# A change to a kernel

A Trainium2 kernel in raw Bass. Each change is traced through the code before it is run; then its result is given, and at the end why.

## The inputs

From the reference program:

~~~python
D_MODEL = 1024
BATCH = 1
SEQ = 1024
DEPTH = 1
GDN_HEADS = 8
GDN_HEAD_DIM = 128
GDN_WIDTH = GDN_HEADS * GDN_HEAD_DIM
GDN_CHUNK = 64
CONV_K = 5
DIL_GROUPS = ((128, 1), (512, 4), (2048, 16))
DIL_N_GROUPS = 3
DIL_HEADS_PER_GROUP = 4
DIL_HEADS = DIL_N_GROUPS * DIL_HEADS_PER_GROUP
DIL_HEAD_DIM = 128
DIL_WIDTH = DIL_HEADS * DIL_HEAD_DIM
DIL_OUT_WIDTH = DIL_HEADS_PER_GROUP * DIL_HEAD_DIM
DIL_BLOCK = 64
REL_BUCKETS = 32
REL_MAX_DIST = 1024
D_FF = 4 * D_MODEL
EPS = 1e-6
NEG = -1e30
C_QA = 0
C_KA = C_QA + GDN_WIDTH
C_VA = C_KA + GDN_WIDTH
C_ZA = C_VA + GDN_WIDTH
C_AF = C_ZA + GDN_WIDTH
C_AB = C_AF + GDN_HEADS
C_BF = C_AB + GDN_HEADS
C_BB = C_BF + GDN_HEADS
C_QB = C_BB + GDN_HEADS
C_KB = C_QB + DIL_WIDTH
C_VB = C_KB + DIL_WIDTH
C_GA = C_VB + DIL_WIDTH
C_GB = C_GA + D_MODEL
IN_COLS = C_GB + D_MODEL
CHUNK = 64
N_META = 16
D_MIX = D_MODEL
D_LRU = D_MIX // 2
D_ATT = D_MIX - D_LRU
N_ATT_HEADS = 4
ATT_VDIM = D_ATT // N_ATT_HEADS
N_LRU_BLOCKS = 8
def setup_inputs(seed=0):
    out = dict(first_inputs(seed))
    for name, value in second_inputs(seed + 1).items():
        if name != "x":
            out[name + "_2"] = value
    return out
def setup_inputs(seed=0):
    import zlib
    import numpy as np
    out = dict(_drawn_inputs(seed))
    spreads = {}
    factors = {}
    for name, (base, spread) in spreads.items():
        noise = np.random.default_rng([zlib.crc32(name.encode()), seed]).standard_normal(out[name].shape)
        drawn = base * np.exp(spread * noise) if base else spread * noise
        out[name] = __import__('jax').numpy.asarray(drawn.astype(out[name].dtype))
    for name, factor in factors.items():
        out[name] = (out[name] * factor).astype(out[name].dtype)
    return out
~~~

## The kernel

This version passes the check below. Parts that the changes do not touch are left out, as marked.

~~~python
from contextlib import ExitStack
import numpy as np
import concourse.bass as bass
from concourse import mybir
ALU = mybir.AluOpType
ACT = mybir.ActivationFunctionType
AX = mybir.AxisListType
F32 = mybir.dt.float32
F32R = mybir.dt.float32r
U8 = mybir.dt.uint8
P = 128
S = 1024
T = 1040
KT = 8
# ... lines 15 to 18 left out
SLOT = 2048
NAR = 52304
# ... lines 21 to 23 left out
    def __init__(self, nc, ctx, name, keys, step=1):
        self.sem = ctx.enter_context(nc.semaphore(name))
        self.name, self.step = name, step
        self.keys = list(keys)
        self.value = {k: step * (i + 1) for i, k in enumerate(self.keys)}
        self.n = 0
    def tick(self, key):
        assert self.n < len(self.keys) and self.keys[self.n] == key, (self.name, key, self.keys[self.n:self.n + 1])
        self.n += 1
        return self.sem, self.step
# ... lines 34 to 39 left out
    def tick(self):
        self.n += 1
        return self.sem, 1
# ... lines 43 to 46 left out
        self.do, self.seen = do, {}
    def wait_ge(self, flow, key):
        v = flow.at(key)
        if v > self.seen.get(flow.name, 0):
            self.seen[flow.name] = v
            self.do.wait_ge(flow.sem, v)
def merged(*threads):
    live = [[k, n, 0, a, b] for k, n, a, b in threads]
    order = []
    while live:
        t = min(live, key=lambda t: t[3] + (t[4] - t[3]) * (t[2] + 1) / t[1])
        order.append(t[0])
        t[2] += 1
        if t[2] == t[1]:
            live.remove(t)
    return order
def walk(order, make):
    live = {}
    for key in order:
        if key not in live:
            live[key] = make(key)
        next(live[key], None)
    for g in live.values():
        for _ in g:
            pass
def idle(n):
    for _ in range(n):
        yield
def bc(ap, *shape):
    return ap.to_broadcast(list(shape))
def view(v, shape):
    if len(shape) == 2:
        v = v.rearrange("p (a b) -> p a b", a=shape[0])
    if len(shape) == 3:
        v = v.rearrange("p (a b c) -> p a b c", a=shape[0], b=shape[1])
    return v
def program(nc, x, wst, wab, cwt, vecs, gate, relb, meta, lam, lruw, cst, onehot, rope, msk, out):
# ... lines 84 to 90 stand in the diff
                    if off:
                        c2.enter_context(nc.sbuf_tensor(f"b{off}_{n}", [P, off], F32))
                    wins[off, n] = c2.enter_context(nc.sbuf_tensor(f"r{off}_{n}", [P, n], F32R))
        ar = ctx.enter_context(nc.sbuf_tensor("ar", [P, NAR], F32))
        mk = ctx.enter_context(nc.sbuf_tensor("mk", [P, 7, 512], U8))
        ps = ctx.enter_context(nc.psum_tensor("ps", [P, 4096], F32))
        sc_g = nc.dram_tensor("sc_g", [16, 2, 512], F32, kind="Internal").ap()
        sc_o = nc.dram_tensor("sc_o", [8, P, 1024], F32, kind="Internal").ap()
# ... lines 99 to 102 left out
        def flow(name, keys, step=1):
            return Flow(nc, ctx, name, keys, step)
        def A(off, *shape):
            return view(ar[:, off:off + int(np.prod(shape))], shape)
        def R_(off, *shape):
            return view(wins[off, int(np.prod(shape))][:, :], shape)
        def bank(i, n=512):
            return ps[:, 512 * i:512 * i + n]
# ... lines 111 to 116 left out
        def stage_ends(en, name, k, left=False):
            if not left:
                stage_left(en, name, k)
            for other in ended:
# ... lines 121 to 129 stand in the diff
            sp.do.dma_start(place, wst[n]).then_inc(*f.tick(n))
        hT = A(0, KT, S)
        C0 = 16384
        ident, Um, Lm, MkF, MkB, ones = [A(C0 + 128 * i, 128) for i in range(6)]
        gates0 = C0 + 768
        gt = {n: A(gates0 + 128 * i, 8, 16) for i, n in enumerate(["g", "beta", "ngc", "gc", "egl", "dec", "negc", "egc"])}
        V0 = gates0 + 1024
# ... lines 137 to 140 left out
        R = 18432
# ... lines 142 to 270 left out
        ssq, ssk, sso, nk = [[A(o + 256 + 16 * j + 8 * i, 8) for i in range(2)] for j in range(4)]
# ... lines 272 to 316 left out
        fin_mm = flow("fin_mm", fins)
# ... lines 318 to 322 left out
        NPREP, NINV, NSCAN, NFIN = 16, 22, 3, 4
        plan = [merged((("prep", 0), 2 * NPREP, 0.0, 1.0), (("gates",), 14, 0.0, 0.9), (("bias",), 13, 0.3, 1.0))]
        for s in range(16):
            h, part = divmod(s, 2)
            threads = [(("inv", h, part), NINV, 0.0, 1.0)]
            if part == 1:
                threads.append((("scan", h, 0, 2), 2 * NSCAN, 0.5, 1.0))
            elif s >= 2:
                threads.append((("scan", h - 1, 2, 8), 6 * NSCAN, 0.0, 0.75))
            if part == 1 and s >= 3:
                threads.append((("fin", (s - 3) // 2), NFIN, 0.12, 0.48))
            if s < 14:
                threads.append((("prep%d" % part, h + 1), NPREP + 8 * (h + 1 in GATES), 0.0, 1.0))
# ... lines 336 to 342 stand in the diff
            return ap.rearrange("p (c n) -> p c n", c=4)
# ... lines 344 to 347 left out
        def q4(ap, j):
            return ap[:, 128 * j:128 * j + 128]
# ... lines 350 to 354 left out
        def mixed(base, b, j=None):
# ... lines 356 to 375 left out
        def pe_gates(t):
# ... lines 377 to 399 left out
        def pe_bank(t, f, key, projection=False):
# ... lines 401 to 503 left out
        def pe_scan(t, h, n0, n1):
# ... lines 505 to 541 left out
        def pe_fin(t, h):
# ... lines 543 to 545 left out
            for hf in range(2):
                bk = pe_bank5(t, fin_z, (h, hf))
                for j in range(4):
                    o = t.do.transpose(q4(bk, j), q4(oc[h % 2], 4 * hf + j), ident)
                o.then_inc(*fin_mm.tick((h, hf)))
                yield
        def pe_bias(t):
# ... lines 553 to 562 left out
        def pe_delta(t):
            def make(key):
# ... lines 565 to 571 stand in the diff
            tm, ga, be = gt["egc"], gt["g"], gt["beta"]
            pgv = bank(4)[:, 0:256].rearrange("p (c n) -> p c n", c=8)
# ... lines 574 to 578 left out
            a.do.activation(tm, tm, ACT.Exp, scale=-1.0).then_inc(*act_step.tick())
            a.do.activation(dtb[:, 16:32], dtb[:, 16:32], ACT.Exp).then_inc(*gate_a.tick("rate"))
            a.wait_ge(act_step, act_step.n)
            a.do.activation(tm, tm, ACT.Ln, bias=1.0).then_inc(*gate_a.tick("ln"))
            yield
            a.do.activation(be, pgv[:, :, 16:32], ACT.Exp, scale=-1.0).then_inc(*gate_a.tick("beta"))
# ... lines 585 to 588 left out
            a.do.activation(A(gates0 + 128 * 4, 128), pc[:, 128:256], ACT.Exp).then_inc(*gate_a.tick("egl"))
# ... lines 590 to 592 left out
            a.do.activation(gcT, bank(4)[:, 0:128], ACT.Copy).then_inc(*gate_a.tick("rows"))
            yield
        def act_part(a, h, s, hf, dst, scale=1.0):
            key = (h, s, hf)
            a.wait_ge(prep_mm, key)
            a.do.activation(dst[:, 512 * hf:512 * hf + 512], bank(place_of["prep_ev", key]), ACT.Copy, scale=scale).then_inc(*prep_ev.tick(key))
# ... lines 599 to 606 left out
        def act_squares(a, h, hf, s, ss, order):
            bk = bank(place_of["prep_ev", (h, s, hf)])
# ... lines 609 to 624 left out
        def act_fill(a, h):
# ... lines 626 to 630 left out
        def act_prep0(a, h):
# ... lines 632 to 715 left out
        def act_inv(a, h, part):
            k = lambda n: (h, part, n)
            before = hp[hp.index((h, part)) - 1] if (h, part) != (0, 0) else None
# ... lines 719 to 736 left out
            for n in LV:
# ... lines 738 to 740 left out
                if n < 6:
                    a.wait_ge(inv_mm, k(("XT", n)))
                    a.wait_ge(inv_dve, k(("XT", n - 1)))
                    a.do.activation(Xb, bank(3), ACT.Copy).then_inc(*inv_act.tick(k(("Xb", n))))
                    yield
                yield
        def act_scan(a, h, n0, n1):
            q = h % 2
            for n in range(n0, n1):
# ... lines 750 to 752 left out
                a.do.activation(WN, bank(6)[:, 0:256], ACT.Copy).then_inc(*scan_w.tick((h, n)))
                yield
                if n < 4:
                    a.wait_ge(scan_mm, (h, n, "o"))
                    if h >= 2:
                        a.wait_ge(fin_mm, (h - 2, 1))
# ... lines 759 to 762 left out
        def act_fin(a, h):
# ... lines 764 to 772 left out
        def act_bias(a):
            yield
            for n in range(12):
# ... lines 776 to 778 left out
                a.do.activation(trow[n % 2], bank(6 + n % 2)[:, 0:384], ACT.Copy).then_inc(*bias_row.tick(n))
                yield
        def act_delta(a):
            def make(key):
# ... lines 783 to 789 stand in the diff
            ga, tm, be = gt["g"], gt["egc"], gt["beta"]
# ... lines 791 to 818 left out
            v.do.tensor_tensor(A(gates0 + 128 * 5, 128), pc[:, 128:256], A(gates0 + 128 * 3, 128), ALU.subtract).then_inc(*gate_v.tick("dec"))
# ... lines 820 to 846 left out
        def dve_prep0(v, h):
# ... lines 848 to 850 left out
        def dve_prep1(v, h):
# ... lines 852 to 915 left out
        def dve_scan(v, h, n0, n1):
            q = h % 2
            B6, B7 = bank(6), bank(7)
            for n in range(n0, n1):
# ... lines 920 to 935 left out
                lo, hi = min(cc), max(cc)
# ... lines 937 to 948 left out
        def dve_fin(v, h):
# ... lines 950 to 955 left out
            for hf in range(2):
                v.wait_ge(fin_mm, (h, hf))
# ... lines 958 to 961 left out
        def dve_delta(v):
            def make(key):
                what, *of = key
                if what == "prep":
# ... lines 966 to 972 stand in the diff
            yield from idle(17 if h in GATES else 9)
# ... lines 974 to 978 left out
        def pool_inv(p, h, part):
            k = lambda n: (h, part, n)
            before = hp[hp.index((h, part)) - 1] if (h, part) != (0, 0) else None
            if before:
                p.wait_ge(inv_dve, (*before, "aq"))
# ... lines 984 to 992 left out
            if before:
                p.wait_ge(inv_mm, (*before, ("Y", 6)))
# ... lines 995 to 997 left out
        def pool_scan(p, h, n0, n1):
# ... lines 999 to 1015 left out
        def pool_fin(p, h):
# ... lines 1017 to 1023 left out
        def pool_delta(p):
# ... lines 1025 to 1028 left out
            o.then_inc(*filled.tick("raw"))
            def make(key):
# ... lines 1031 to 1037 stand in the diff
            yield from idle(13)
            sp.wait_ge(gate_a, "rows")
# ... lines 1040 to 1059 left out
        def sp_fill(sp, h):
            yield from sp_gate(sp, h, "g0")
            yield from sp_gate(sp, h, "g1")
        def sp_prep0(sp, h):
# ... lines 1064 to 1069 left out
        def sp_prep1(sp, h):
# ... lines 1071 to 1076 left out
        def sp_inv(sp, h, part):
# ... lines 1078 to 1082 left out
        def sp_fin(sp, h):
            yield from idle(3)
            sp.wait_ge(fin_z, (h, 1))
            sp.do.dma_start(sc_o[h], zt[h % 2]).then_inc(*o_saved[h % 2].tick(h))
            yield
        def sp_bias(sp):
# ... lines 1089 to 1093 left out
        def sp_delta(sp):
            sp.do.dma_start(oh, onehot).then_inc(*bias_in.tick("oh"))
            sp.do.dma_start(rb, relb).then_inc(*bias_in.tick("rb"))
            def make(key):
# ... lines 1098 to 1122 stand in the diff
                g, hh = divmod(n, 4)
                if g < 2:
                    src, dst = sc_t[n][127:127 + 128 * 383].rearrange("(a b) -> a b", b=383)[:, 0:256], bias[g][:, hh, :]
                else:
# ... lines 1127 to 1133 stand in the diff
            if g == 1:
                return [(r * 256 + a, n) for r in range(4) for a, n in ((0, 64), (64, 128), (192, 64))]
            return [(128 * i, 128) for i in range(8)]
        def tiles(g):
            if g == 2:
                return [(128 * i, 128 * i, 128, 0, [(i, 0, 128)]) for i in range(8)]
            L = S // DIL[g]
            res = []
            place_of = {a: (i, n) for i, (a, n) in enumerate(chunks(g))}
            for r in range(DIL[g]):
                for i in range(L // 128):
                    q0 = 128 * i
                    k0, k1 = max(q0 - 64, 0), min(q0 + 192, L)
                    parts, k = [], k0
                    while k < k1:
                        ci, n = place_of[r * L + k]
                        parts.append((ci, k - k0, n))
                        k += n
                    res.append((r * L + q0, r * L + k0, k1 - k0, k0 - (q0 - 64), parts))
            return res
# ... lines 1154 to 1162 stand in the diff
        ga_in = flow("ga_in", range(4), 16)
        tile_list = [(g, i) for g in range(3) for i in range(len(tiles(g)))]
        def tile_order(first, rest):
# ... lines 1166 to 1174 left out
        att_mm = flow("att_mm", tile_order(["s"], ["t", "u"]))
# ... lines 1176 to 1180 left out
        att_pv = flow("att_pv", [(g, i) for g, i in tile_list if len(tiles(g)[i][4]) == 2])
        att_o = flow("att_o", tile_list)
# ... lines 1183 to 1195 stand in the diff
                t.wait_ge(dil_ev, dil_keys[i - 2])
            else:
# ... lines 1198 to 1209 stand in the diff
                    yield
        def pe_qk(t, g):
            for c in range(2):
# ... lines 1213 to 1234 stand in the diff
                qo, ko, nk, bo, parts = todo[i]
                n = TN[g, i]
                SP = ps[:, 1024:2048].rearrange("p (h n) -> p h n", h=4)
                t.wait_ge(dil_ev, qk_keys(g)[-1])
# ... lines 1239 to 1245 stand in the diff
            for i in range(len(todo)):
                if i + 1 < len(todo):
                    logits(i + 1)
                yield
                qo, ko, nk, bo, parts = todo[i]
# ... lines 1251 to 1254 left out
                PT3 = PT[x_].rearrange("p (j n) -> p j n", j=8)
                t.wait_ge(att_exp, (g, i))
                if n:
                    before = tile_list[n - 1]
                    t.wait_ge(att_pa, before)
                    if before in att_pv.value:
                        t.wait_ge(att_pv, before)
# ... lines 1262 to 1264 left out
                o.then_inc(*att_mm.tick((g, i, "t")))
# ... lines 1266 to 1268 left out
                if len(parts) == 2:
                    t.wait_ge(att_pv, (g, i))
                t.wait_ge(dil_ev, v_keys(g)[-1])
                if n:
# ... lines 1273 to 1279 stand in the diff
            for key in gb_keys:
                yield from pe_cols(t, key, GB0 + key[1], key[2], key[3])
        def pe_dilated(t):
            for order in plan_dil:
# ... lines 1284 to 1290 stand in the diff
                            key = ("qk", g, c, sl, ct, hf)
                            yield from idle(2)
                            n = 512 // dil
                            dv = dstt[:, 2 * sl + ct, :].rearrange("p (r l) -> p l r", r=dil)[:, n * hf:n * hf + n, :]
                            sv = bank(dil_ev.keys.index(key) % 2).rearrange("p (l r) -> p l r", r=dil)
                            a.wait_ge(dil_mm, key)
                            if g == 0:
# ... lines 1298 to 1314 stand in the diff
                nk = todo[i][2]
                x_ = TN[g, i] % 2
                L3 = Lb[x_].rearrange("p (h n) -> p h n", h=4)[:, :, 0:nk]
                a.wait_ge(att_neg, (g, i))
                for hh in range(4):
                    o = a.do.activation(L3[:, hh, :], L3[:, hh, :], ACT.Exp, bias=nm[x_][:, hh:hh + 1], accum_out=Ob[x_][:, 516 + hh:517 + hh])
# ... lines 1321 to 1323 left out
            for i in range(len(todo)):
# ... lines 1325 to 1328 left out
                parts = todo[i][4]
# ... lines 1330 to 1332 left out
                PT3 = PT[x_].rearrange("p (j n) -> p j n", j=8)
                a.wait_ge(att_mm, (g, i, "t"))
                if wide(parts):
                    a.do.activation(PT3[:, 0:4, :], T3[:, 0:4, :], ACT.Copy).then_inc(*att_pa.tick((g, i)))
                else:
# ... lines 1338 to 1340 left out
                    a.do.activation(ov, iv_, ACT.Copy).then_inc(*att_pa.tick((g, i)))
                yield
                a.wait_ge(att_mm, (g, i, "u"))
                if n >= 2:
                    a.wait_ge(att_saved[x_], tile_list[n - 2])
                a.do.activation(Ob[x_][:, 0:512], bank(6), ACT.Copy).then_inc(*att_o.tick((g, i)))
                yield
        def act_gb(a, _):
            for i, key in enumerate(gb_keys):
                yield from idle(2)
                a.wait_ge(dil_mm, key)
                a.wait_ge(att_mm, (1, 7, "u"))
# ... lines 1353 to 1358 stand in the diff
        def dve_att(v, g):
            todo = tiles(g)
            def logits(i):
                qo, ko, nk, bo, parts = todo[i]
                n = TN[g, i]
                x_ = n % 2
                SP = ps[:, 1024:2048].rearrange("p (h n) -> p h n", h=4)
# ... lines 1366 to 1368 left out
                v.wait_ge(att_mm, (g, i, "s"))
                if n >= 2:
                    v.wait_ge(att_mm, (*tile_list[n - 2], "t"))
                v.do.tensor_tensor(L3, SP[:, :, 0:nk], bias[g][:, :, bo:bo + nk], ALU.add).then_inc(*att_sum.tick((g, i)))
# ... lines 1373 to 1377 left out
                v.do.tensor_scalar(nm[x_], O[:, 512:516], -1.0, None, ALU.mult).then_inc(*att_neg.tick((g, i)))
            logits(0)
            yield
            for i in range(len(todo)):
# ... lines 1382 to 1385 left out
                parts = todo[i][4]
                x_ = TN[g, i] % 2
                T3 = ps[:, 2048:3072].rearrange("p (j n) -> p j n", j=8)
                PT3 = PT[x_].rearrange("p (j n) -> p j n", j=8)
                if len(parts) == 2:
                    v.wait_ge(att_mm, (g, i, "t"))
                    if wide(parts):
                        v.do.tensor_copy(PT3[:, 4:8, :], T3[:, 4:8, :]).then_inc(*att_pv.tick((g, i)))
                    else:
                        m = parts[1][2]
                        ov = PT[x_].rearrange("p (h j n) -> p h j n", h=4, j=2)[0:m, :, 1, :]
                        iv_ = ps[0:m, 2048:3072].rearrange("p (h j n) -> p h j n", h=4, j=2)[:, :, 1, :]
                        v.wait_ge(att_pa, (g, i))
# ... lines 1399 to 1419 stand in the diff
            yield
            for i, (qo, *_) in enumerate(tiles(g)):
                yield from idle(3)
                x_ = TN[g, i] % 2
                r, l = divmod(qo, L)
                s0 = r + dil * l
                sp.wait_ge(att_o, (g, i))
                sp.wait_ge(att_exp, (g, i))
                sp.do.dma_start(sc_b[g][s0:s0 + dil * 127 + 1:dil, :], Ob[x_]).then_inc(*att_saved[x_].tick((g, i)))
                yield
        def sp_gb(sp, _):
            sp.wait_ge(gate_saved[0], gate_parts[-2])
            sp.wait_ge(gate_saved[1], gate_parts[-1])
# ... lines 1433 to 1454 stand in the diff
        cb_in = flow("cb_in", range(3), 16)
# ... lines 1456 to 1475 left out
        def pe_br(t, sec):
            src, nk = ((oT, 8), (obT, 4))[sec]
            for cb in range(4):
                n = (BA0, BB0)[sec] + cb
                place, f = w_slot(n)
                bv = view(place, (8, 256))
                for ct in range(2):
                    for hf in range(2):
                        k = (sec, cb, ct, hf)
                        hs = slice(512 * hf, 512 * hf + 512)
# ... lines 1486 to 1488 left out
                        if sec:
                            t.wait_ge(obT_set, 7)
# ... lines 1491 to 1496 stand in the diff
        def pe_cb(t):
# ... lines 1498 to 1511 left out
        def act_cb(a):
# ... lines 1513 to 1517 left out
            for i in range(8):
                yield
                a.wait_ge(cb_mm, i)
                a.do.activation(obT[:, :, 128 * i:128 * i + 128], bank(7).rearrange("p (j n) -> p j n", j=4), ACT.Copy).then_inc(*obT_set.tick(i))
# ... lines 1522 to 1525 left out
        def dve_cb(v):
# ... lines 1527 to 1533 left out
            for g in range(3):
                v.do.tensor_tensor(m[g], m[g], M4, ALU.subtract).then_inc(*cb_exp_in.tick(g))
# ... lines 1536 to 1563 left out
        def dve_br0(v):
            for k in br_keys[:16]:
                _, cb, ct, hf = k
# ... lines 1567 to 1571 left out
        def dve_branches(v):
            walk(plan_br, lambda key: dve_cb(v) if key[0] == "cb" else dve_br0(v))
            for k in br_keys[16:]:
                _, cb, ct, hf = k
# ... lines 1576 to 1587 left out
                sc = CBt[2][:, i, 512:516].rearrange("p (h n) -> p h n", n=1).to_broadcast([P, 4, 128])
                p.do.tensor_tensor(u, u, sc, ALU.mult).then_inc(*cb_u2.tick(i))
# ... lines 1590 to 1599 stand in the diff
                g_, f = gate_piece(k)
                if i >= 3:
# ... lines 1602 to 1622 left out
        h2 = (R_(0, 8, 1024), R_(39488, 8, 1024))
        WO0 = 50
        i8 = range(8)
        i8h = [(i, hf) for i in i8 for hf in range(2)]
        rows_mm = flow("rows_mm", [(i, cb) for i in i8 for cb in range(4)])
        rows_ev = flow("rows_ev", rows_mm.keys)
        row_in = flow("row_in", ["lnpost", "lnmlp", "meta", "lnmlppost", "nw2", "fnorm"], 16)
# ... lines 1630 to 1636 stand in the diff
                for hf in range(2):
                    if i:
                        t.wait_ge(turned_lo, ("h2", i - 1, hf))
                    for j in range(4):
                        kt = 4 * hf + j
                        o = t.do.transpose(q4(bank(4 + hf), j), JKn[:, 128 * kt:128 * kt + 128], ident)
                    o.then_inc(*turned.tick(("h2", i, hf)))
            for i in range(8):
                for cb in range(4):
                    place, f = w_slot(WO0 + cb)
                    wv = view(place, (8, 256))
# ... lines 1648 to 1661 left out
        def act_rows(a):
            def highs(i):
                for hf in range(2):
                    a.wait_ge(turned, ("h2", i, hf))
                    a.do.activation(h2[0][:, 4 * hf:4 * hf + 4, 128 * i:128 * i + 128], bank(4 + hf).rearrange("p (j n) -> p j n", j=4), ACT.Copy).then_inc(*turned_hi.tick(("h2", i, hf)))
            for i in range(8):
                y = YT[i % 2]
                for cb in range(4):
# ... lines 1670 to 1672 left out
                    a.do.activation(y[:, 256 * cb:256 * cb + 256], bank(cb, 256), ACT.Copy, scale=0.5).then_inc(*rows_ev.tick((i, cb)))
# ... lines 1674 to 1684 left out
        def dve_rows(v):
            def lows(i):
                sl = slice(128 * i, 128 * i + 128)
                for hf in range(2):
                    v.wait_ge(turned_hi, ("h2", i, hf))
                    v.do.tensor_tensor(h2[1][:, 4 * hf:4 * hf + 4, sl], bank(4 + hf).rearrange("p (j n) -> p j n", j=4), h2[0][:, 4 * hf:4 * hf + 4, sl].bitcast(F32), ALU.subtract).then_inc(*turned_lo.tick(("h2", i, hf)))
# ... lines 1691 to 1705 left out
                v.do.tensor_scalar(s1, s1, 1.0 / 1024, EPS, ALU.mult, ALU.add).then_inc(*norm_eps.tick(("h2", i)))
                v.wait_ge(row_in, "lnmlp")
                v.wait_ge(norm_pow, ("h2", i))
                v.do.scalar_tensor_tensor(out=JKn, in0=x1[:, i, :], scalar=s1, in1=mrow, op0=ALU.mult, op1=ALU.mult).then_inc(*norm_out.tick(("h2", i)))
# ... lines 1710 to 1715 left out
                p.do.tensor_tensor(st4[:, 8 + i:9 + i], st4[:, 8 + i:9 + i], mh_t, ALU.pow).then_inc(*norm_pow.tick(("h2", i)))
# ... lines 1717 to 1756 left out
        def mm3(t, o, l, r, first, last):
            t.do.matmul(o, l[0], r[0], start=first, stop=False)
            t.do.matmul(o, l[0], r[1], start=False, stop=False)
            return t.do.matmul(o, l[1], r[0], start=False, stop=last)
# ... lines 1761 to 1764 left out
        FT = [A(26624 + 512 * i, 512) for i in range(4)]
# ... lines 1766 to 1774 left out
        FFJ = {("ff1", 0): 0}
# ... lines 1776 to 1785 left out
        for (what, c), j in FFJ.items():
# ... lines 1787 to 1939 left out
                    v.do.tensor_tensor(fT[c % 2][1][:, ct, hs], ft, fT[c % 2][0][:, ct, hs].bitcast(F32), ALU.subtract).then_inc(*ff1_dve.tick(("lo", *k)))
# ... lines 1941 to 2065 left out
        PIECES = ((0, 16, 0), (16, 512, 0), (528, 512, 512))
# ... lines 2067 to 2076 left out
        PJV = 42
        for (what, ct), j in PJ.items():
            last_use[j] = pj_mm, (what, ct + 1, 2)
        for sl in range(2):
# ... lines 2081 to 2087 left out
        for key in plan_lru:
# ... lines 2089 to 2123 left out
        def pe_cols3(t, what, ct0, ns, after=None):
# ... lines 2125 to 2794 left out
def constants():
# ... lines 2796 to 2809 left out
    for g, dil in enumerate((1, 4, 8)):
# ... lines 2811 to 2818 left out
    inv = np.power(f(500000.0), -np.arange(0, 16, 2, dtype=f) / f(16)).astype(f)
# ... lines 2820 to 2829 left out
def stream(inp):
# ... lines 2831 to 2840 left out
    qb, kb, vb = 4128, 4128 + 1536, 4128 + 3072
    ga = vb + 1536
    gates = [ga + 256 * j for j in range(8)]
    for h in range(8):
        if 1 <= h <= 4:
            s.append(cols(w_in, gates[h - 1]))
        s.append(cols(w_in, 128 * h, 1024 + 128 * h))
# ... lines 2848 to 2855 stand in the diff
        s.append(cols(w_in, gates[j]))
    for j in range(4):
        s.append(cols(inp["w_branch_a"][0], 256 * j))
    for j in range(4):
        s.append(cols(inp["w_branch_b"][0], 256 * j))
# ... lines 2861 to 2874 left out
def kernel(**inputs):
# ... lines 2876 to 2880 left out
    def put(name, a):
        a = np.ascontiguousarray(a)
        arrays[name] = a
        return nc.dram_tensor(name, a.shape, mybir.dt.from_np(a.dtype), kind="ExternalInput").ap()
# ... lines 2885 to 2911 left out
~~~

## The check

Each version is built for the chip and then run in the instruction-level simulator with its race detector on. The run must end, and the outputs must be finite and agree with the reference within bounds. A version can fail by a data race, a semaphore race, a deadlock, NaN or inf, wrong values, a read of memory that it has not written, or a refusal by the build. The simulator fills memory that was never written with NaN and refuses most reads of bytes that still belong to an earlier tile.

## Change 1, to the kernel above

~~~diff
--- before.py
+++ after.py
@@ -84,7 +84,7 @@
     with ExitStack() as ctx:
         wins = {}
         for off, n in ([(0, 8192), (39488, 8192), (51776, 128), (51904, 128)] + [(1024 * i, 1024) for i in range(8)]
-                       + [(39488 + 1024 * i, 1024) for i in range(8)] + [(SLOT * i, SLOT) for i in (6, 7, 13, 14, 15, 16, 17, 18)]
+                       + [(39488 + 1024 * i, 1024) for i in range(8)] + [(SLOT * i, SLOT) for i in (4, 5, 6, 7, 13, 14, 15, 16, 17, 18)]
                        + [(30720 + SLOT * i, SLOT) for i in range(4)] + [(39488 + SLOT * i, SLOT) for i in range(4)] + [(8192, 1024), (9216, 1024)] + [(47680, SLOT), (49728, SLOT)]):
             if (off, n) not in wins:
                 with ExitStack() as c2:
@@ -121,9 +121,12 @@
                 if other != name:
                     en.wait_ge(ended[other], k)
         NW, W2 = 102, 54
+        NS, QK0, VW0, GB0 = 26, (22, 30, 36), (26, 28, 34), 40
         w_loaded = [flow(f"w_loaded{i}", [n for n in range(NW) if (n % 4 if n < W2 else n % 2) == i], 16) for i in range(4)]
         def w_slot(n):
             i = n % 4 if n < W2 else n % 2
+            if NS <= n < GB0 + 2:
+                return A(8192 + 2 * SLOT * (1 - n % 2), SLOT), w_loaded[i]
             return A(49728 if n == W2 else 8192 + SLOT * i, SLOT), w_loaded[i]
         def w_load(sp, n):
             place, f = w_slot(n)
@@ -336,7 +339,7 @@
             else:
                 threads.append((("fill", 8 + part), 16, 0.0, 1.0))
             plan.append(merged(*threads))
-        plan.append(merged((("scan", 7, 2, 8), 6 * NSCAN, 0.0, 0.3), (("fin", 7), NFIN, 0.32, 0.5), (("qk", 0), 33, 0.0, 1.0)))
+        plan.append(merged((("scan", 7, 2, 8), 6 * NSCAN, 0.0, 0.3), (("fin", 7), NFIN, 0.32, 0.5), (("qk", 0), 33, 0.0, 1.0), (("split",), 5, 0.6, 0.97)))
         def col(n, c, d, h):
             return gt[n][:, POS[c], d * 8 + h:d * 8 + h + 1]
         def four(ap):
@@ -565,7 +568,7 @@
                 what, *of = key
                 if what == "prep":
                     return both(pe_prep0(t, 0), pe_prep1(t, 0))
-                return {"gates": pe_gates, "prep0": pe_prep0, "prep1": pe_prep1, "inv": pe_inv, "scan": pe_scan, "fin": pe_fin, "bias": pe_bias, "qk": pe_qk, "fill": pe_fill}[what](t, *of)
+                return {"gates": pe_gates, "prep0": pe_prep0, "prep1": pe_prep1, "inv": pe_inv, "scan": pe_scan, "fin": pe_fin, "bias": pe_bias, "qk": pe_qk, "fill": pe_fill, "split": lambda t: idle(1)}[what](t, *of)
             for order in plan:
                 walk(order, make)
         def act_gates(a):
@@ -783,7 +786,7 @@
                 what, *of = key
                 if what == "prep":
                     return both(act_prep0(a, 0), act_prep1(a, 0))
-                return {"gates": act_gates, "prep0": act_prep0, "prep1": act_prep1, "inv": act_inv, "scan": act_scan, "fin": act_fin, "bias": act_bias, "qk": act_qk, "fill": act_fill}[what](a, *of)
+                return {"gates": act_gates, "prep0": act_prep0, "prep1": act_prep1, "inv": act_inv, "scan": act_scan, "fin": act_fin, "bias": act_bias, "qk": act_qk, "fill": act_fill, "split": act_h_split}[what](a, *of)
             for order in plan:
                 walk(order, make)
         def dve_gates(v):
@@ -966,7 +969,7 @@
                     return both(dve_prep0(v, 0), dve_prep1(v, 0))
                 if what in ("bias", "qk", "fill"):
                     return idle(1)
-                return {"gates": dve_gates, "prep0": dve_prep0, "prep1": dve_prep1, "inv": dve_inv, "scan": dve_scan, "fin": dve_fin}[what](v, *of)
+                return {"gates": dve_gates, "prep0": dve_prep0, "prep1": dve_prep1, "inv": dve_inv, "scan": dve_scan, "fin": dve_fin, "split": dve_h_split}[what](v, *of)
             for order in plan:
                 walk(order, make)
         def pool_prep1(p, h):
@@ -1031,7 +1034,7 @@
                 what, *of = key
                 if what == "prep":
                     return both(idle(NPREP), pool_prep1(p, 0))
-                return idle(1) if what in ("gates", "prep0", "bias", "qk", "fill") else {"prep1": pool_prep1, "inv": pool_inv, "scan": pool_scan, "fin": pool_fin}[what](p, *of)
+                return idle(1) if what in ("gates", "prep0", "bias", "qk", "fill", "split") else {"prep1": pool_prep1, "inv": pool_inv, "scan": pool_scan, "fin": pool_fin}[what](p, *of)
             for order in plan:
                 walk(order, make)
         def sp_gates(sp):
@@ -1098,25 +1101,28 @@
                 what, *of = key
                 if what == "prep":
                     return both(sp_prep0(sp, 0), sp_prep1(sp, 0))
-                return idle(1) if what == "scan" else {"gates": sp_gates, "prep0": sp_prep0, "prep1": sp_prep1, "inv": sp_inv, "fin": sp_fin, "bias": sp_bias, "qk": sp_qk, "fill": sp_fill}[what](sp, *of)
+                return idle(1) if what in ("scan", "split") else {"gates": sp_gates, "prep0": sp_prep0, "prep1": sp_prep1, "inv": sp_inv, "fin": sp_fin, "bias": sp_bias, "qk": sp_qk, "fill": sp_fill}[what](sp, *of)
             for order in plan:
                 walk(order, make)
         o = R
-        qp = [A(o + 8192 * i, 4, 1024) for i in range(2)]
-        kp = [A(o + 8192 * i + 4096, 4, 1024) for i in range(2)]
-        o += 16384
-        Vt = A(o, 12, 512)
-        o += 6144
-        bias = [A(o, 4, 256), A(o + 1024, 4, 256), A(o + 2048, 4, 128)]
-        o += 2560
+        qp, kp = A(o, 4, 1024), A(o + 4096, 4, 1024)
+        o += 8192
+        Vt = [A(o, 9, 512), A(o + 4608, 12, 512), A(o, 8, 512)]
+        VT1 = o + 4608
+        o += 10752
         Lb = [A(o + 1024 * i, 1024) for i in range(2)]
         o += 2048
+        nm = [A(o + 4 * i, 4) for i in range(2)]
+        o += 64
+        assert o == 39488
+        o += 8192
         PT = [A(o + 1024 * i, 1024) for i in range(2)]
         o += 2048
         Ob = [A(o + 520 * i, 520) for i in range(2)]
         o += 1040
-        nm = [A(o + 4 * i, 4) for i in range(2)]
-        assert o + 8 <= NAR
+        BIAS1 = o
+        bias = [A(gates0, 4, 256), A(BIAS1, 4, 256), A(BIAS1 + 1024, 4, 128)]
+        assert BIAS1 + 1536 <= NAR
         bias_set = flow("bias_set", range(12), 16)
         def sp_skew(sp):
             for n in range(12):
@@ -1127,7 +1133,6 @@
                     src, dst = sc_t[n][191:191 + 128 * 383].rearrange("(a b) -> a b", b=383)[:, 0:128], bias[2][:, hh, :]
                 sp.do.dma_start(dst, src).then_inc(*bias_set.tick(n))
         DIL = (1, 4, 8)
-        QK0, VW0, GB0 = 22, 26, 40
         def chunks(g):
             if g == 0:
                 return [(0, 64)] + [(64 + 128 * i, 128) for i in range(7)] + [(960, 64)]
@@ -1154,9 +1159,9 @@
         def wide(parts):
             return len(parts) == 2 and all(n == 128 for _, _, n in parts)
         qk_keys = lambda g: [("qk", g, c, sl, ct, hf) for c in range(2) for sl in range(2) for ct in range(2) for hf in range(2)]
-        v_keys = lambda g: [("v", g, i) for i in range(len(chunks(g)))]
+        v_keys = lambda g: [("v", g, sl, i) for sl in range(2) for i in range(len(chunks(g)))]
         gb_keys = [("gb", c, ct, hf) for c in range(2) for ct in range(2) for hf in range(2)]
-        dil_keys = qk_keys(0) + v_keys(0) + qk_keys(1) + v_keys(1) + qk_keys(2) + v_keys(2) + gb_keys
+        dil_keys = qk_keys(0) + v_keys(0) + v_keys(1) + qk_keys(1) + v_keys(2) + qk_keys(2) + gb_keys
         dil_mm = flow("dil_mm", dil_keys)
         dil_ev = flow("dil_ev", dil_keys)
         gb_saved = [flow(f"gb_saved{q}", gb_keys[q::4], 16) for q in range(4)]
@@ -1183,13 +1188,55 @@
         att_saved = [flow(f"att_saved{x_}", [k for n, k in enumerate(tile_list) if n % 2 == x_], 16) for x_ in range(2)]
         TN = {k: n for n, k in enumerate(tile_list)}
         steps_att = lambda g: 4 * len(tiles(g)) + 2
-        plan_dil = [[("v", 0)] * 10,
-                    merged((("att", 0), 34, 0.0, 1.0), (("qk", 1), 33, 0.0, 1.0)), [("v", 1)] * 13,
-                    merged((("att", 1), 34, 0.0, 1.0), (("qk", 2), 33, 0.0, 1.0)), [("v", 2)] * 9,
+        plan_dil = [[("v", 0)] * 19,
+                    merged((("att", 0), 34, 0.0, 1.0), (("v", 1), 25, 0.0, 1.0)), [("qk", 1)] * 33,
+                    merged((("att", 1), 34, 0.0, 1.0), (("v", 2), 17, 0.0, 1.0)), [("qk", 2)] * 33,
                     merged((("att", 2), 34, 0.0, 1.0), (("gb", 3), 17, 0.0, 1.0))]
-        gbst = [A(R + 20480 + 512 * i, 512) for i in range(4)]
-        mT, oT = A(R, 8, 1024), A(R + 8192, 8, 1024)
-        oa_in = flow("oa_in", [0], 16)
+        gbst = [A(gates0 + 512 * i, 512) for i in range(2)] + [A(BIAS1 + 512 * i, 512) for i in range(2)]
+        mT, oT = A(R, 8, 1024), A(VT1, 8, 1024)
+        oa_in = flow("oa_in", range(3), 16)
+        def act_h_split(a):
+            for r in range(4):
+                a.wait_ge(fin_mm, (7, 1))
+                if r >= 2:
+                    a.wait_ge(turned_lo, ("rest", r - 2))
+                a.do.activation(R_(34816 + SLOT * (r % 2), SLOT), A(SLOT * r, SLOT), ACT.Copy).then_inc(*turned_hi.tick(("rest", r)))
+                yield
+            act_w_split(a, NS)
+            yield
+        def dve_h_split(v):
+            for r in range(4):
+                v.wait_ge(fin_mm, (7, 1))
+                v.wait_ge(turned_hi, ("rest", r))
+                v.do.tensor_tensor(R_(39488 + SLOT * r, SLOT), A(SLOT * r, SLOT), R_(34816 + SLOT * (r % 2), SLOT).bitcast(F32), ALU.subtract).then_inc(*turned_lo.tick(("rest", r)))
+                yield
+            dve_w_split(v, NS)
+            yield
+        def act_h_round(a):
+            a.wait_ge(dil_mm, qk_keys(0)[-1])
+            for kt in range(0, 8, 2):
+                a.wait_ge(turned_lo, ("rest", kt // 2))
+                a.do.activation(R_(1024 * kt, 1024), A(1024 * kt, 1024), ACT.Copy).then_inc(*turned_hi.tick(("round", kt)))
+        def dve_h_round(v):
+            v.wait_ge(dil_mm, qk_keys(0)[-1])
+            for kt in range(1, 8, 2):
+                v.wait_ge(turned_lo, ("rest", kt // 2))
+                v.do.tensor_copy(R_(1024 * kt, 1024), A(1024 * kt, 1024)).then_inc(*turned_lo.tick(("round", kt)))
+        def split_keys(odd):
+            return [("rest", r) for r in range(4)] + [("w", NS)] + [("round", kt) for kt in range(odd, 8, 2)] + [("w", n) for n in range(NS + 1, GB0 + 2)]
+        def w_pair(n):
+            o = 8192 + 2 * SLOT * (1 - n % 2)
+            return R_(o + SLOT, SLOT), R_(o, SLOT)
+        def act_w_split(a, n):
+            place, f = w_slot(n)
+            a.wait_ge(f, n)
+            if n < NS + 2:
+                a.wait_ge(dil_mm, ("qk", 0, n - NS, 1, 1, 1))
+            a.do.activation(w_pair(n)[0], place, ACT.Copy).then_inc(*turned_hi.tick(("w", n)))
+        def dve_w_split(v, n):
+            hi, lo = w_pair(n)
+            v.wait_ge(turned_hi, ("w", n))
+            v.do.tensor_tensor(lo, w_slot(n)[0], hi.bitcast(F32), ALU.subtract).then_inc(*turned_lo.tick(("w", n)))
         def dil_bank(t, key):
             i = dil_mm.keys.index(key)
             if i >= 2:
@@ -1198,12 +1245,20 @@
                 t.wait_ge(prep_ev, halves[-1])
             return bank(i % 2)
         def pe_cols(t, key, n, ct, hf):
-            place, f = w_slot(n)
-            wv = view(place, (8, 256))
-            t.wait_ge(f, n)
+            cs, hs = slice(128 * ct, 128 * ct + 128), slice(512 * hf, 512 * hf + 512)
+            if n < NS:
+                place, f = w_slot(n)
+                wv = view(place, (8, 256))
+                t.wait_ge(f, n)
+            else:
+                wv = [view(w_, (8, 256)) for w_ in w_pair(n)]
+                t.wait_ge(turned_lo, ("w", n))
             bk = dil_bank(t, key)
             for kt in range(8):
-                o = t.do.matmul(bk, wv[:, kt, 128 * ct:128 * ct + 128], hT[:, kt, 512 * hf:512 * hf + 512], start=(kt == 0), stop=(kt == 7))
+                if n < NS:
+                    o = t.do.matmul(bk, wv[:, kt, cs], hT[:, kt, hs], start=(kt == 0), stop=(kt == 7))
+                else:
+                    o = mm3(t, bk, [w_[:, kt, cs] for w_ in wv], [h_[:, kt, hs] for h_ in h2], kt == 0, kt == 7)
                 if kt == 7:
                     o.then_inc(*dil_mm.tick(key))
                 if kt % 4 == 3:
@@ -1213,22 +1268,23 @@
                 for sl in range(2):
                     for ct in range(2):
                         for hf in range(2):
-                            yield from pe_cols(t, ("qk", g, c, sl, ct, hf), QK0 + 6 * g + 2 * c + sl, ct, hf)
+                            yield from pe_cols(t, ("qk", g, c, sl, ct, hf), QK0[g] + 2 * c + sl, ct, hf)
         def pe_v(t, g):
             dil = DIL[g]
             L = S // dil
-            for i, (a, n) in enumerate(chunks(g)):
-                bk = dil_bank(t, ("v", g, i))
-                for sl in range(2):
-                    place, f = w_slot(VW0 + 6 * g + sl)
-                    wv = view(place, (8, 256))
-                    t.wait_ge(f, VW0 + 6 * g + sl)
+            for sl in range(2):
+                n = VW0[g] + sl
+                wv = [view(w_, (8, 256)) for w_ in w_pair(n)]
+                t.wait_ge(turned_lo, ("w", n))
+                for i, (a, m) in enumerate(chunks(g)):
+                    bk = dil_bank(t, ("v", g, sl, i))
+                    r, l = divmod(a, L)
                     for kt in range(8):
-                        r, l = divmod(a, L)
-                        lh = hT[:, kt, r + dil * l:r + dil * l + dil * (n - 1) + 1:dil]
-                        o = t.do.matmul(bk[0:n, 256 * sl:256 * sl + 256], lh, wv[:, kt, :], start=(kt == 0), stop=(kt == 7))
-                o.then_inc(*dil_mm.tick(("v", g, i)))
-                yield
+                        t.wait_ge(turned_lo if kt % 2 else turned_hi, ("round", kt))
+                        lh = [h_[:, kt, r + dil * l:r + dil * l + dil * (m - 1) + 1:dil] for h_ in h2]
+                        o = mm3(t, bk[0:m, 0:256], lh, [w_[:, kt, :] for w_ in wv], kt == 0, kt == 7)
+                    o.then_inc(*dil_mm.tick(("v", g, sl, i)))
+                    yield
         def pe_att(t, g):
             todo = tiles(g)
             def logits(i):
@@ -1239,7 +1295,7 @@
                 if n:
                     t.wait_ge(att_sum, tile_list[n - 1])
                 for hh in range(4):
-                    o = t.do.matmul(SP[:, hh, 0:nk], qp[g % 2][:, hh, qo:qo + 128], kp[g % 2][:, hh, ko:ko + nk], start=True, stop=True)
+                    o = t.do.matmul(SP[:, hh, 0:nk], qp[:, hh, qo:qo + 128], kp[:, hh, ko:ko + nk], start=True, stop=True)
                 o.then_inc(*att_mm.tick((g, i, "s")))
             logits(0)
             yield
@@ -1273,7 +1329,7 @@
                     t.wait_ge(att_o, tile_list[n - 1])
                 for hh in range(4):
                     for j, (ci, c0, m) in enumerate(parts):
-                        o = t.do.matmul(q4(bank(6), hh), PT3[0:m, 2 * hh + j, :], Vt[0:m, ci, 128 * hh:128 * hh + 128], start=(j == 0), stop=(j == len(parts) - 1))
+                        o = t.do.matmul(q4(bank(6), hh), PT3[0:m, 2 * hh + j, :], Vt[g][0:m, ci, 128 * hh:128 * hh + 128], start=(j == 0), stop=(j == len(parts) - 1))
                 o.then_inc(*att_mm.tick((g, i, "u")))
                 yield
         def pe_gb(t, _):
@@ -1284,7 +1340,7 @@
                 walk(order, lambda key: {"qk": pe_qk, "v": pe_v, "att": pe_att, "gb": pe_gb}[key[0]](t, key[1]))
         def act_qk(a, g):
             dil = DIL[g]
-            for c, (dstt, scale) in enumerate(((qp[g % 2], 128.0 ** -0.5), (kp[g % 2], 1.0))):
+            for c, (dstt, scale) in enumerate(((qp, 128.0 ** -0.5), (kp, 1.0))):
                 for sl in range(2):
                     for ct in range(2):
                         for hf in range(2):
@@ -1298,17 +1354,24 @@
                                 a.wait_ge(z_out, 7)
                                 a.wait_ge(scan_mm, (6, 7, "o"))
                                 a.wait_ge(scan_kd, (6, 7))
-                            if g == 2:
-                                a.wait_ge(att_mm, (0, 7, "u"))
+                            if g:
+                                a.wait_ge(att_mm, (g - 1, 7, "s"))
                             a.do.activation(dv, sv, ACT.Copy, scale=scale).then_inc(*dil_ev.tick(key))
+                            if g and (ct, hf) == (0, 1):
+                                act_w_split(a, QK0[g] + 2 * c + sl + 1)
         def act_v(a, g):
-            for i, (_, n) in enumerate(chunks(g)):
-                key = ("v", g, i)
-                yield
-                a.wait_ge(dil_mm, key)
-                if g:
-                    a.wait_ge(att_mm, (g - 1, 7, "u"))
-                a.do.activation(Vt[0:n, i, :], bank(dil_ev.keys.index(key) % 2)[0:n, :], ACT.Copy).then_inc(*dil_ev.tick(key))
+            if g == 0:
+                act_h_round(a)
+            for sl in range(2):
+                for i, (_, n) in enumerate(chunks(g)):
+                    key = ("v", g, sl, i)
+                    yield
+                    a.wait_ge(dil_mm, key)
+                    if g == 2:
+                        a.wait_ge(att_mm, (0, 7, "u"))
+                    a.do.activation(Vt[g][0:n, i, 256 * sl:256 * sl + 256], bank(dil_ev.keys.index(key) % 2)[0:n, 0:256], ACT.Copy).then_inc(*dil_ev.tick(key))
+                    if i == 4:
+                        act_w_split(a, VW0[g] + sl + 1)
         def act_att(a, g):
             todo = tiles(g)
             def logits(i):
@@ -1353,6 +1416,8 @@
                 if i >= 4:
                     a.wait_ge(gb_saved[i % 4], gb_keys[i - 4])
                 a.do.activation(gbst[i % 4], bank(dil_ev.keys.index(key) % 2), ACT.Tanh, scale=0.5).then_inc(*dil_ev.tick(key))
+                if i == 1:
+                    act_w_split(a, GB0 + 1)
         def act_dilated(a):
             for order in plan_dil:
                 walk(order, lambda key: {"qk": act_qk, "v": act_v, "att": act_att, "gb": act_gb}[key[0]](a, key[1]))
@@ -1399,21 +1464,39 @@
                         v.do.tensor_copy(ov, iv_).then_inc(*att_pv.tick((g, i)))
                 yield
                 yield
+        def dve_qk(v, g):
+            for n in range(4):
+                yield from idle(4)
+                dve_w_split(v, QK0[g] + n + 1)
+                yield from idle(4)
+        def dve_v(v, g):
+            if g == 0:
+                dve_h_round(v)
+            for sl in range(2):
+                yield from idle(5)
+                dve_w_split(v, VW0[g] + sl + 1)
+                yield from idle(len(chunks(g)) - 5)
+        def dve_gb(v, _):
+            yield from idle(4)
+            dve_w_split(v, GB0 + 1)
         def dve_dilated(v):
             for order in plan_dil:
-                walk(order, lambda key: {"qk": lambda *_: idle(1), "v": lambda *_: idle(1), "att": dve_att, "gb": lambda *_: idle(1)}[key[0]](v, key[1]))
+                walk(order, lambda key: {"qk": dve_qk, "v": dve_v, "att": dve_att, "gb": dve_gb}[key[0]](v, key[1]))
         def sp_qk(sp, g):
             for c in range(2):
                 for sl in range(2):
                     yield from idle(8)
                     sp.wait_ge(dil_mm, ("qk", g, c, sl, 1, 1))
-                    w_load(sp, QK0 + 6 * g + 2 * c + sl + 4)
+                    if g:
+                        w_load(sp, QK0[g] + 2 * c + sl + 2)
+                    elif sl == 0:
+                        w_load(sp, NS + c)
         def sp_v(sp, g):
             n = len(chunks(g))
-            yield from idle(n)
-            sp.wait_ge(dil_mm, ("v", g, n - 1))
             for sl in range(2):
-                w_load(sp, VW0 + 6 * g + sl + 4)
+                yield from idle(n)
+                sp.wait_ge(dil_mm, ("v", g, sl, n - 1))
+                w_load(sp, VW0[g] + sl + 2)
         def sp_att(sp, g):
             dil = DIL[g]
             L = S // dil
@@ -1433,22 +1516,27 @@
             sp.wait_ge(att_mm, (1, 7, "u"))
             sp.wait_ge(o_saved[0], 6)
             sp.wait_ge(o_saved[1], 7)
-            sp.do.dma_start(oT, sc_o.rearrange("a p n -> p a n")).then_inc(*oa_in.tick(0))
+            sp.do.dma_start(oT[:, 0:6, :], sc_o[0:6].rearrange("a p n -> p a n")).then_inc(*oa_in.tick(0))
             for i, key in enumerate(gb_keys):
                 yield from idle(2)
                 _, c, ct, hf = key
                 sp.wait_ge(dil_ev, key)
                 sp.do.dma_start(sc_h[12 + 2 * c + ct][:, 512 * hf:512 * hf + 512], gbst[i % 4]).then_inc(*gb_saved[i % 4].tick(key))
                 if i % 4 == 3:
-                    w_load(sp, GB0 + c + 4)
+                    for n in range(2):
+                        w_load(sp, GB0 + 2 + 2 * c + n)
         def sp_dilated(sp):
             for order in plan_dil:
                 walk(order, lambda key: {"qk": sp_qk, "v": sp_v, "att": sp_att, "gb": sp_gb}[key[0]](sp, key[1]))
+            for kt in (6, 7):
+                sp.wait_ge(att_mm, (2, kt, "t"))
+                sp.wait_ge(oa_in, kt - 6)
+                sp.do.dma_start(oT[:, kt, :], sc_o[kt]).then_inc(*oa_in.tick(kt - 5))
             sp.wait_ge(att_mm, (2, 7, "s"))
             for cb in range(4):
                 sp.do.dma_start(mT[:, 2 * cb:2 * cb + 2, :], sc_h[2 * cb:2 * cb + 2].rearrange("a p n -> p a n")).then_inc(*ga_in.tick(cb))
-        obT = A(R + 16384, 4, 1024)
-        CB0 = R + 20480
+        obT = A(R + 8192, 4, 1024)
+        CB0 = VT1 + 8192
         CBt = [A(CB0 + 4160 * i, 8, 520) for i in range(3)]
         gtmp = [A(C0 + 128 + 512 * i, 512) for i in range(3)]
         M4, D4 = A(CB0 + 12480, 8, 4), A(CB0 + 12512, 8, 4)
@@ -1491,6 +1579,8 @@
                         else:
                             t.wait_ge(oa_in, 0)
                         for kt in range(nk):
+                            if not sec and kt >= 6:
+                                t.wait_ge(oa_in, kt - 5)
                             o = t.do.matmul(br_bank(k), bv[:, kt, 128 * ct:128 * ct + 128], src[:, kt, hs], start=(kt == 0), stop=(kt == nk - 1))
                         o.then_inc(*br_mm.tick(k))
                         yield
@@ -1590,10 +1680,10 @@
         def sp_branches(sp):
             sp.wait_ge(att_saved[0], tile_list[22])
             sp.wait_ge(att_saved[1], tile_list[23])
+            for q in range(4):
+                sp.wait_ge(gb_saved[q], gb_keys[4 + q])
             for g in range(3):
                 sp.do.dma_start(CBt[g], sc_b[g].rearrange("(i p) n -> p i n", p=P)).then_inc(*cb_in.tick(g))
-            for q in range(4):
-                sp.wait_ge(gb_saved[q], gb_keys[4 + q])
             def gate_load(i):
                 k = br_keys[16 + i]
                 _, cb, ct, hf = k
@@ -1630,7 +1720,8 @@
         x_set = flow("x_set", [(n, i) for n in (1, 2) for i in i8])
         x_saved = flow("x_saved", [(n, i) for n in (1, 2) for i in i8], 16)
         norm_out = flow("norm_out", [("h2", i) for i in i8] + [("m", 0)] + [("u", i) for i in i8])
-        turned, turned_hi, turned_lo = [flow(n, [("h2", i, hf) for i, hf in i8h] + [("m", 0, hf) for hf in range(2)] + [("u", i, hf) for i, hf in i8h]) for n in ("turned", "turned_hi", "turned_lo")]
+        turned, turned_hi, turned_lo = [flow(n, before + [("h2", i, hf) for i, hf in i8h] + [("m", 0, hf) for hf in range(2)] + [("u", i, hf) for i, hf in i8h])
+                                        for n, before in (("turned", []), ("turned_hi", split_keys(0)), ("turned_lo", split_keys(1)))]
         def pe_rows(t):
             def turn(i):
                 t.wait_ge(norm_out, ("h2", i))
@@ -2848,8 +2939,8 @@
         s.append(cols(w_in, 2048 + 128 * h, 3072 + 128 * h))
     for j in (4, 5):
         s.append(cols(w_in, gates[j]))
-    for g in range(3):
-        for base in (qb, kb, vb):
+    for g, bases in ((0, (qb, kb, vb)), (1, (vb, qb, kb)), (2, (vb, qb, kb))):
+        for base in bases:
             for j in range(2):
                 s.append(cols(w_in, base + 512 * g + 256 * j))
     for j in (6, 7):
~~~

### Trace

1. Hunks in order.
 - `wins` gains (SLOT*4, SLOT) and (SLOT*5, SLOT): F32R windows at 8192 and 10240.
 - `w_slot`: NS=26; slots n in 26..41 lie at 8192+4096*(1-n%2): even 12288, odd 8192. Semaphores stay n%4.
 - `plan` gets a ("split",) thread; five dispatch tables get an entry.
 - The layout after R=18432 is redone: qp, kp single; Vt three ways; PT, Ob, bias move.
 - `v_keys`, `dil_keys`, `plan_dil`, `gbst`, `oT`, `oa_in` change; split and round helpers are added.
 - `pe_cols`, `pe_v` use three F32R products; act, dve and sp sides follow.
 - `sp_gb`, `sp_dilated`, `pe_br` split the oT load; `sp_branches` moves its gb_saved waits; obT and CB0 move.
 - `turned_hi`, `turned_lo` get leading keys; `stream` reorders the columns.

2. Stream order. Slots 22..25 are qb,kb of group 0; 26,27 v0; 28,29 v1; 30..33 q1,k1; 34,35 v2; 36..39 q2,k2; 40,41 gates. QK0=(22,30,36), VW0=(26,28,34), GB0=40 agree with `bases` (vb, qb, kb).

3. Address map. qp 18432..22527, kp 22528..26623, o=26624. Vt[0] is 9*512=4608, to 31232; Vt[1] at VT1=31232, 6144 to 37376; Vt[2] 26624..30720. o=26624+10752=37376. Lb to 39424, nm to 39488: the assert holds. Then 39488..47680 is the low part of h. PT 47680..49728, Ob to 50768, BIAS1=50768, +1536=52304=NAR, so that assert holds with equality. gates0=16384+768=17152; bias[0] is 1024 there, to 18176, which is V0.

4. Are the windows present? `w_pair(n)`: even n gives o=12288, hi (14336, 2048), lo (12288, 2048): SLOT*7 and SLOT*6, in the list. Odd gives hi 10240=SLOT*5, lo 8192=SLOT*4: both added. `R_(34816 + SLOT*(r%2))`: 34816=17*2048, and 36864=18*2048, present. `R_(39488+SLOT*r)`: present. `R_(1024*kt,1024)`: present. `h2` is (0,8192),(39488,8192). Closed. The window is named `r{off}_{n}`; unique pairs are guarded by `not in wins`.

5. Scratch for the split, 34816..38912, overlaps Vt[1]'s tail (to 37376) and Lb (from 37376). Vt[1] and Lb are written in plan_dil later by Activation and Vector after `turned_lo ("rest",3)` has been reached: v(0) needs round, whose waits cover rest 0..3. The split runs in the last delta plan, which also holds scan 7. Does the scan still use 34816..38912 or 39488..47680? The split waits `fin_mm (7,1)`, the last fin transpose; pe_fin(7) follows the scan of head 7. Fin's later reads are `zt`, `oc`; their addresses are in left-out lines. sp_fin saves zt[h%2] after fin_z. A DMA read of zt[1] or zt[0] in flight when the split writes 39488.. would race; addresses of zt are not printed, so this cannot be decided. The former layout also put Vt, PT, Ob in 34816..45000 with only left-out waits.

6. Flow order on Activation for `turned_hi`: rest 0..3, ("w",26), round 0,2,4,6, then w 27..41. `act_h_split` gives rest and w26. v(0): `act_h_round` runs at first next, giving rounds; then at sl=0,i==4 w(27), sl=1,i==4 w(28). plan 2: att 0 with v 1: w(29), w(30). qk 1: at (ct,hf)==(0,1) for four (c,sl): 31,32,33,34. v 2: VW0=34: 35,36. qk 2: 37,38,39,40. gb: i==1: 41. Sequence 27..41 complete. Vector: rest, w26, round 1,3,5,7, then dve_v 27,28; 29,30; dve_qk 31..34; 35,36; 37..40; dve_gb 41. Matches `split_keys(1)`.

7. Loads: w_loaded[i] keys are n%4==i in ascending order, and the DMA `tick` must come in order; wst is read by n. Before: sp_fill etc. load up to 21+4=25 presumably in sequence. sp_qk(0): c=0,sl=0 loads 26, c=1,sl=0 loads 27. sp_v(0): 28, 29. sp_v(1): VW0=28: 30, 31. sp_qk(1): 32..35. sp_v(2): 36,37. sp_qk(2): 38..41. sp_gb: i=3 c=0: 42,43; i=7 c=1: 44,45. Then previously GB0+c+4=44,45 after 42,43 from sp_v(2)... so the end state is the same 45. Complete.

8. Overwrite by loads. Slot 26 at 12288..14336 is old slot 2 (n%4==2), i.e. weight 22; loaded after dil_mm(qk,0,0,0,1,1), which is weight 22's last use. Slot 27 at 8192 is old slot 0, weight 24 (c=1,sl=0): waits its last. Split hi of 26 at 14336 = old slot 3 = weight 23: `act_w_split` with n=26 waits ("qk",0,0,1,1,1), weight 23 done. For 27: hi at 10240 = slot 1, weight 25: waits ("qk",0,1,1,1,1). Good. Later: load 28 into 12288 after ("v",0,0,last), PE's last use of weight 26. hi of 28 is written after the load of 28, hence after that. Closed, likewise for others by pair parity.

9. Load 42, 43 at slots n%4: 8192+2048*2=12288, 14336: weight 40's lo and hi. Issued after dil_ev of gb i=3, whose Activation evacuation followed the matmul of 40. Loads 44,45 at 8192, 10240 after i=7: weight 41. Good.

10. Deadlock checks. Activation in act_v(0), sl=0,i=4: needs load 27, made after qk 0 c=1,sl=0; fine. At sl=1,i=4: load 28, after all of sl=0's matmuls; PE for sl=1 i<=4 needs w27. Fine. act_v(1) sl=0 i=4: split 29, load 29 after ("v",0,1,last): done. sl=1: split 30 needs load 30 after ("v",1,0,last). Fine. qk 1 at (c0,sl0): split 31, load 31 after ("v",1,1,last): done. At c0 sl1: split 32, load 32 after weight 30's last; that is before sl=1. Fine; at (1,1): split 34, load after weight 32. v 2: 35 loaded after weight 33; 36 after v sl0. qk2: 37 after v2 sl1; 40 after weight 38. gb i=1: 41 after weight 39. Closed.

11. Does `act_h_split` in the delta plan block? split r waits fin_mm (7,1); the Activation thread interleaves qk evacuations. Bank evacuations by Activation up to 0.6 of the plan precede it; fin and scan end by 0.5 nominally. If Activation waits fin_mm(7,1) while PE, before the fin, waits for dil_ev that Activation issues later, there is a cycle. In PE's merged order fin ends at 0.5, about qk unit 16 of 33; Activation at 0.6 has issued about qk step 19 units, more than PE needs by 0.5. Same merged order governs all engines. Fine. `act_w_split(26)`: at the thread's fifth unit, 0.97, waits ("qk",0,0,1,1,1), key 7, needs evictions of keys up to 5; issued by then. Load 26 waits in SP order on ("qk",0,0,0,1,1). Fine. Vector at ("rest") waits turned_hi similarly.

12. Round in place: hT rounded to F32R over itself after dil_mm(qk_keys(0)[-1]) and turned_lo rest kt//2 (the subtract read it). turned_hi/lo waits in pe_v: odd kt on turned_lo, even on turned_hi: matches. Low parts: is lo written before? turned_lo ("round",kt odd) follows rest 3 in value, since the count is in-order: first pe_v waits turned_lo ("w",26), after rest 3. Closed.

13. Is `act_w_split` after act_h_round safe within act queue: hi reads f32 place, writes elsewhere. Vector subtract in place: out lo and in0 the same bytes 12288, under another name, one element at a time; in1 bitcast F32. Exact elementwise overlap with two SBUF inputs, not a 2-port mode by the Trainium skill's VectorE page (`tensor_tensor` has none), so the overlap warning does not bite. Activation's read of the same bytes ended (turned_hi waited). For Vector, was the load waited? turned_hi ("w",n) follows Activation's wait on the load.

14. Banks: pe_v writes bank[0:m, 0:256]; each key uses index%2 with `dil_bank` waiting dil_ev of i-2. att uses banks 2..6. Key order is v0, v1, qk1, v2, qk2, matching plan_dil (v 19 units: 18 yields+1; v1 25: 12 chunks; v2 17).

15. att operands. qp for g=1 written with wait att_mm (0,7,"s"): all of g=0's logits; qk 1 follows att 0 in the Activation order. Vt[0] overwritten by Vt[2] after (0,7,"u"); is 7 the last tile of each g? Eight tiles per group. Vt[1] is not touched meanwhile. pe_att waits `dil_ev v_keys(g)[-1]` and `qk_keys(g)[-1]`.

16. bias[0] sits over gates0, i.e. "g","beta",.. columns. `sp_skew` writes bias when? Its call site is left out among sp lines; in the passing code bias lay at R+22528.., also used by the delta phase, so the skew must follow the delta. Does it wait for the last readers of gt and of the new Ob/BIAS1 bytes (scan `col` reads by Vector and Activation)? `sp_skew` prints no wait before its first `dma_start` with the loop at

    for n in range(12): ... sp.do.dma_start(dst, src)

 Lines between are context from the diff with no omission, so waits sit at the call site or are inherited on SP. By the end of sp_delta, SP has waited dil_mm ("qk",0,1,1,1,1) and fin_z (7,1), which follows the whole scan of head 7; the last reads of gates by scan are upstream of that. Bytes 50768..52304 hold two small windows (51776, 51904) whose users are unseen.

17. gbst[0..1] at gates0..18176 over bias[0]; used in gb during att 2: bias[0] last read in att 0; act waits att_mm (1,7,"u"). gbst[2..3] at BIAS1..51792 = bias[1], last read att 1 logits; att_mm (1,7,"u") is after. bias[2] at 51792. Good.

18. oT at VT1 31232..39424: spans Vt[1] (31232..37376) and Lb (37376..39424). Tiles 0..5 end at 31232+6144=37376, loaded after att_mm(1,7,"u"): Vt[1] free. kt 6 is 37376..38400 = Lb[0], kt 7 = Lb[1]. Lb's last reader in att 2 is the transposes: tile (2,6) has n=22, x=0, Lb[0]; (2,7) Lb[1]; waits "t" of each. Good. oa_in waits between ticks order the three.

19. mT at R 18432..26624 = qp,kp: loaded after (2,7,"s"). obT at R+8192=26624..30720 = Vt[2], written in act_cb, after all "u"? obT_set follows cb_mm, CBt loads from sc_b of every tile, which needs att_o. CB0=39424: CBt starts in nm (39424) and covers h low, to 39424+12480=51904, M4/D4 to 51936: overlaps PT, Ob, BIAS1 with gbst[2..3]. sp_branches waits att_saved[22],[23] and now gb_saved first. Readers of h low: gb matmuls, covered by gb_saved. nm readers: Exp, before att_saved. PT read by "u", before att_o, before att_saved. W2 slot 49728 is n==54, later. The gtmp at C0+128=16512..18048 overlaps gates0 and gbst[0..1], used later by gates after gb_saved likely; left out.

20. Does CBt's end conflict with the C7 of later buffers above 51936? Formerly CB0=R+20480=38912, ending 51424; now +512. Windows 51776, 51904 and any rows at 51424..51936 used in the branches are in left-out lines.

21. `h2` and `mm3` are Python names bound later in `program`; the generators execute after definition presumably, as pe_delta functions are called at the end. `st4`, `turned_hi` likewise. F32R matmul: stationary lh strided with dil, as before; stationary F32R up to 128 columns, moving 256 or 512. All writers of h2's F32R windows write through R_ names: h hi via round, lo via subtract, w via hi/lo. The weights 22..25 stay plain F32.

22. `turned_*` flows elsewhere use values from `at`, so the prefix shifts consistently. Race of the flows: act alone ticks turned_hi and Vector alone turned_lo in these phases.

23. Weighing: counts, order, addresses and waits close on the printed lines. The riskiest access is the write of low parts over 39488..47680 during fin 7; `v.wait_ge(fin_mm, (7, 1))` closes it for the scan, but the DMA out of `zt` and users of 51424..51936 stay unseen. The forecast is a pass, with residual risk of a data race there.

Verdict before the run: it passes the check (chance of passing: 66 in 100).

### Result

The version read memory that it had not written, or went out of bounds.

~~~text
RuntimeError: Attempt to read data for sbuf tensor r0_8192 (id: 6) accessed memory that's potentially conflicting with
  - r0_1024 (line 93, 
~~~

## Why change 1 failed

Another version passed the same check. Against the failing version:

~~~diff
--- before.py
+++ after.py
@@ -1195,6 +1195,7 @@
         gbst = [A(gates0 + 512 * i, 512) for i in range(2)] + [A(BIAS1 + 512 * i, 512) for i in range(2)]
         mT, oT = A(R, 8, 1024), A(VT1, 8, 1024)
         oa_in = flow("oa_in", range(3), 16)
+        hT_part = [R_(1024 * kt, 1024) for kt in range(8)], [R_(39488 + SLOT * (kt // 2), SLOT)[:, 1024 * (kt % 2):1024 * (kt % 2) + 1024] for kt in range(8)]
         def act_h_split(a):
             for r in range(4):
                 a.wait_ge(fin_mm, (7, 1))
@@ -1216,12 +1217,12 @@
             a.wait_ge(dil_mm, qk_keys(0)[-1])
             for kt in range(0, 8, 2):
                 a.wait_ge(turned_lo, ("rest", kt // 2))
-                a.do.activation(R_(1024 * kt, 1024), A(1024 * kt, 1024), ACT.Copy).then_inc(*turned_hi.tick(("round", kt)))
+                a.do.activation(hT_part[0][kt], hT[:, kt, :], ACT.Copy).then_inc(*turned_hi.tick(("round", kt)))
         def dve_h_round(v):
             v.wait_ge(dil_mm, qk_keys(0)[-1])
             for kt in range(1, 8, 2):
                 v.wait_ge(turned_lo, ("rest", kt // 2))
-                v.do.tensor_copy(R_(1024 * kt, 1024), A(1024 * kt, 1024)).then_inc(*turned_lo.tick(("round", kt)))
+                v.do.tensor_copy(hT_part[0][kt], hT[:, kt, :]).then_inc(*turned_lo.tick(("round", kt)))
         def split_keys(odd):
             return [("rest", r) for r in range(4)] + [("w", NS)] + [("round", kt) for kt in range(odd, 8, 2)] + [("w", n) for n in range(NS + 1, GB0 + 2)]
         def w_pair(n):
@@ -1258,7 +1259,7 @@
                 if n < NS:
                     o = t.do.matmul(bk, wv[:, kt, cs], hT[:, kt, hs], start=(kt == 0), stop=(kt == 7))
                 else:
-                    o = mm3(t, bk, [w_[:, kt, cs] for w_ in wv], [h_[:, kt, hs] for h_ in h2], kt == 0, kt == 7)
+                    o = mm3(t, bk, [w_[:, kt, cs] for w_ in wv], [h_[kt][:, hs] for h_ in hT_part], kt == 0, kt == 7)
                 if kt == 7:
                     o.then_inc(*dil_mm.tick(key))
                 if kt % 4 == 3:
@@ -1281,7 +1282,7 @@
                     r, l = divmod(a, L)
                     for kt in range(8):
                         t.wait_ge(turned_lo if kt % 2 else turned_hi, ("round", kt))
-                        lh = [h_[:, kt, r + dil * l:r + dil * l + dil * (m - 1) + 1:dil] for h_ in h2]
+                        lh = [h_[kt][:, r + dil * l:r + dil * l + dil * (m - 1) + 1:dil] for h_ in hT_part]
                         o = mm3(t, bk[0:m, 0:256], lh, [w_[:, kt, :] for w_ in wv], kt == 0, kt == 7)
                     o.then_inc(*dil_mm.tick(("v", g, sl, i)))
                     yield
~~~

The message names `r0_8192` as the tensor read and `r0_1024` as conflicting. `h2` is `(R_(0, 8, 1024), R_(39488, 8, 1024))`, so its high half is the single window `r0_8192`. The same bytes are written under other names: `act_h_round` and `dve_h_round` write `R_(1024 * kt, 1024)`, that is `r0_1024`, `r1024_1024` and so on. `pe_v` then read `h2` in `lh = [h_[:, kt, ...] for h_ in h2]`. The first such read, very likely in `("v", 0, 0, 0)` with kt=0, touches bytes that the checker counts as `r0_1024`'s. The semaphore order is sound: `t.wait_ge(turned_lo if kt % 2 else turned_hi, ("round", kt))`.

The rule comes from the message and the check's statement on bytes belonging to an earlier tile: most reads of bytes last written under one allocated name are refused under an overlapping other. The low half had the same shape: written as `R_(39488 + SLOT * r, SLOT)`, read as `R_(39488, 8, 1024)`.

The repair's `hT_part`, used in `pe_cols` and `pe_v`, reads both halves through the written windows. Its edits to the round helpers only rename operands: `hT[:, kt, :]` is the same bytes as `A(1024 * kt, 1024)`. Addresses and waits stay. By the Trainium skill's SBUF page an operand is one start address and steps, so it is inferred that the names make no difference on a chip; this was not run there.

The trace in hindsight. Step 21 went wrong: "All writers of h2's F32R windows write through R_ names: h hi via round, lo via subtract". It took the shared prefix `R_` for a shared tensor. `R_` looks up `wins[off, n]`, and each entry is its own `nc.sbuf_tensor(f"r{off}_{n}", ...)`; (0, 8192) and (0, 1024) are different tensors on the same bytes. Step 4 had listed both and checked only that they exist. Step 12 closed the reads by semaphore order alone and never compared names. Step 23 then took addresses and waits that close as enough and placed the main risk elsewhere.

The passing kernel showed the convention: `act_rows` writes `h2[0]`, and `dve_rows` reads it back through the same window as it writes `h2[1]`.

Step 13 saw the in-place subtract under another name and closed it on element order; the passing version keeps it, so it does no harm there. Step 5's open zt question and the unseen users in steps 16 and 20 are not faults that a run showed; the passing version keeps that layout too.

Some printed numbers in the trace are also wrong, without bearing on the failure. In step 5, the former layout had `Vt`, `bias` and `Lb` in 34816..45568; `PT` and `Ob` began above that. In steps 19 and 20, `M4` and `D4` take 32 elements each, so `D4` ends at 39424 + 12544 = 51968, not 51936, and formerly ended at 51456, not 51424; step 23 repeats the wrong range.

To carry over. Where overlapping SBUF tensors are allocated by (offset, size), compare for every moved read the exact tensor that wrote the bytes with the tensor that reads them. Equal addresses and a correct wait are not enough for this checker.
